# A change to a kernel

A Trainium2 kernel in Tile. Each change is traced through the code before it is run; then its result is given, and at the end why.

## The inputs

From the reference program:

~~~python
D_MODEL = 2048
BATCH = 1
SEQ = 256
DEPTH = 2
N_MIXERS = 2
N_MLSTM = (DEPTH + 1) // 2
N_GDN = DEPTH // 2
CHUNK = 64
EPS = 1e-6
ML_H = 4
ML_DV = D_MODEL // ML_H
ML_DQK = ML_DV // 2
GATE_SOFTCAP = 15.0
GK_H = 16
GV_H = 32
GD_K = 128
GD_V = 128
CONV_K = 4
MEM_LEN = 256
XA_H = 4
XA_DH = 128
D_FF = 4 * D_MODEL
ML_SPLITS = np.cumsum([ML_H * ML_DQK, ML_H * ML_DQK, ML_H * ML_DV, ML_H * ML_DV, ML_H]).tolist()
ML_IN = 2 * ML_H * ML_DQK + 2 * ML_H * ML_DV + 2 * ML_H
GDN_QKV = 2 * GK_H * GD_K + GV_H * GD_V
GDN_SPLITS = np.cumsum([GDN_QKV, GV_H * GD_V, GV_H]).tolist()
GDN_IN = GDN_QKV + GV_H * GD_V + 2 * GV_H
kernel_name = "hybrid_mlstm_gdn_memxattn_sandwich"
_drawn_inputs = setup_inputs
def setup_inputs(seed: int = 0) -> dict:
    key = jax.random.key(seed)
    ks = jax.random.split(key, 24)
    f32 = jnp.float32
    def nrm(k, shape, fan_in):
        return jax.random.normal(k, shape, f32) * (fan_in ** -0.5)
    def gain(k, shape):
        return 1.0 + 0.02 * jax.random.normal(k, shape, f32)
    dt = jnp.exp(jax.random.uniform(ks[20], (N_GDN, GV_H), f32) * (math.log(0.1) - math.log(0.001)) + math.log(0.001))
    return {
        "x": jax.random.normal(ks[0], (BATCH, SEQ, D_MODEL), f32),
        "mem": jax.random.normal(ks[1], (BATCH, MEM_LEN, D_MODEL), f32),
        "norm_g": gain(ks[2], (DEPTH, 6, D_MODEL)),
        "mem_norm_g": gain(ks[3], (D_MODEL,)),
        "w_mem_kv": nrm(ks[4], (D_MODEL, 2 * XA_H * XA_DH), D_MODEL),
        "w_xq": nrm(ks[5], (DEPTH, D_MODEL, XA_H * XA_DH), D_MODEL),
        "w_xo": nrm(ks[6], (DEPTH, XA_H * XA_DH, D_MODEL), XA_H * XA_DH),
        "w_up": nrm(ks[7], (DEPTH, D_MODEL, D_FF), D_MODEL),
        "w_down": nrm(ks[8], (DEPTH, D_FF, D_MODEL), D_FF),
        "mlstm_w_in": nrm(ks[9], (N_MLSTM, D_MODEL, ML_IN), D_MODEL),
        "mlstm_b_gates": jnp.concatenate([0.1 * jax.random.normal(ks[10], (N_MLSTM, ML_H), f32),
                                          3.0 + 3.0 * jax.random.uniform(ks[11], (N_MLSTM, ML_H), f32)], axis=-1),
        "mlstm_head_g": gain(ks[12], (N_MLSTM, ML_H * ML_DV)),
        "mlstm_w_out": nrm(ks[13], (N_MLSTM, ML_H * ML_DV, D_MODEL), ML_H * ML_DV),
        "gdn_w_in": nrm(ks[14], (N_GDN, D_MODEL, GDN_IN), D_MODEL),
        "gdn_conv_w": nrm(ks[15], (N_GDN, CONV_K, GDN_QKV), CONV_K),
        "gdn_a_log": jnp.log(jax.random.uniform(ks[16], (N_GDN, GV_H), f32, 1.0, 16.0)),
        "gdn_dt_bias": dt + jnp.log(-jnp.expm1(-dt)),
        "gdn_norm_g": gain(ks[17], (N_GDN, GD_V)),
        "gdn_w_out": nrm(ks[18], (N_GDN, GV_H * GD_V, D_MODEL), GV_H * GD_V),
    }
def setup_inputs(seed=0):
    import zlib
    import numpy as np
    out = dict(_drawn_inputs(seed))
    spreads = {}
    factors = {}
    for name, (base, spread) in spreads.items():
        noise = np.random.default_rng([zlib.crc32(name.encode()), seed]).standard_normal(out[name].shape)
        drawn = base * np.exp(spread * noise) if base else spread * noise
        out[name] = __import__('jax').numpy.asarray(drawn.astype(out[name].dtype))
    for name, factor in factors.items():
        out[name] = (out[name] * factor).astype(out[name].dtype)
    return out
~~~

## The kernel

This version passes the check below. Parts that the changes do not touch are left out, as marked.

~~~python
from contextlib import ExitStack
import concourse.bass as bass
from concourse import mybir
from concourse.masks import make_identity
from concourse._compat import with_exitstack
F32 = mybir.dt.float32
F32R = mybir.dt.float32r
AF = mybir.ActivationFunctionType
ALU = mybir.AluOpType
AX = mybir.AxisListType
PSUM = bass.MemoryType.PSUM
P = 128
T = 256
D = 2048
KB = D // P
UK = 4
UN = 512
EPS = 1e-6
ML_H, ML_DQK, ML_DV = 4, 256, 512
# ... lines 20 to 31 left out
class Weights:
    def __init__(self, tc, ctx, ahead, bufs):
        self.nc, self.tc = tc.nc, tc
        self.raw = ctx.enter_context(tc.tile_pool(name="wraw", bufs=bufs[0]))
        self.hi = ctx.enter_context(tc.tile_pool(name="whi", bufs=bufs[1]))
        self.lo = ctx.enter_context(tc.tile_pool(name="wlo", bufs=bufs[2]))
        self.plan, self.ready, self.ahead, self.done, self.taken = [], [], ahead, 0, 0
        self.first, self.splits, self.n_pair = 0, None, 0
    def add(self, key, w, k0, kn, n0, nn, tall=False):
        kk, un = (kn, P) if tall else (UK * P, UN)
        for n in range(n0, n0 + nn, un):
            w_n = min(un, n0 + nn - n)
            for k in range(k0, k0 + kn, kk):
                self.plan.append((key, w[k : min(k + kk, k0 + kn), n : n + w_n], None))
    def add_pair(self, key, w, k0, n0, parts, whole):
        src = w[k0 : k0 + 2 * P, n0 : n0 + 2 * UN]
        self.plan += [(key, src, (part, whole)) for part in parts]
# ... lines 49 to 52 left out
    def begin_pair(self, key, src, part, whole):
        nc, i = self.nc, self.done
        nf = 4 if part else 3
        if part == 0:
            self.n_pair += 1
            if whole:
                raw = self.rawp.tile([P, UK, UN], F32, tag=f"xs{self.n_pair % 2}", name=f"rawp{i}")
                rows_ = [raw[:, 0:2, :], raw[:, 2:4, :]]
            else:
                rows_ = [self.raw.tile([P, 2, UN], F32, tag="raw", name=f"raw{i}_{r}") for r in range(2)]
# ... lines 63 to 65 left out
        (rows_, raw), sums = self.rows, self.sums
        hi, lo = [], []
        def split():
            ht = self.hi.tile([P, UK, UN], F32R, tag="hi", name=f"hi{i}")
            lt = self.lo.tile([P, UK, UN], F32R, tag="lo", name=f"lo{i}")
# ... lines 71 to 80 left out
            t = self.tsum.tile([P, UK, UN], F32, tag="tsum", name=f"tsum{i}")
            sums.append(t)
# ... lines 83 to 94 left out
        self.ready.append((key, hi, lo, nf, UN))
        self.done += 1
        return [split]
    def begin(self, place=None):
# ... lines 99 to 101 left out
        key, src, part = self.plan[self.done]
        if part is not None:
            return self.begin_pair(key, src, *part)
        k, n = src.shape
        kb, i = k // P, self.done
        un = UN * UK // kb
        hi, lo, tiles, halves = [], [], [], []
        def take_tiles():
            if place:
                for j in range(kb):
                    for to, t in zip((hi, lo), place(j)):
                        to.append(t)
                return
            tiles.append(self.hi.tile([P, kb, un], F32R, tag="hi", name=f"hi{i}"))
            tiles.append(self.lo.tile([P, kb, un], F32R, tag="lo", name=f"lo{i}"))
# ... lines 117 to 119 left out
        for k0 in range(0, kb, hb):
            raw = self.raw.tile([P, hb, un], F32, tag="raw", name=f"raw{i}_{k0}")
# ... lines 122 to 142 left out
            halves.append(split)
        self.ready.append((key, hi, lo, kb, n))
        self.done += 1
        return halves
    def prefetch(self, n):
        while self.done < min(len(self.plan), self.taken + n):
            for half in self.begin():
                with self.tc.high_priority(offset=self.first):
                    ins = half()
                if self.splits is not None and ins:
                    self.splits.append(ins[1])
    def take(self, key, ahead=None):
        self.prefetch(ahead or self.ahead)
        k, hi, lo, kb, n = self.ready[self.taken]
        assert k == key, (k, key)
# ... lines 158 to 161 left out
def trunk(ctx: ExitStack, tc, x, mem, norm_g, mem_norm_g, w_mem_kv, w_xq, w_xo, w_up, w_down,
# ... lines 163 to 165 left out
    V, S, G, PE = nc.vector, nc.scalar, nc.gpsimd, nc.tensor
    const = ctx.enter_context(tc.tile_pool(name="const", bufs=1))
    ws = Weights(tc, ctx, ahead=3, bufs=(4, 3, 3))
    ws.rawp = const
    acts = ctx.enter_context(tc.tile_pool(name="acts", bufs=1))
    tmp = ctx.enter_context(tc.tile_pool(name="tmp", bufs=2))
    small = ctx.enter_context(tc.tile_pool(name="small", bufs=2))
    ps = ctx.enter_context(tc.tile_pool(name="ps", bufs=1, space=PSUM))
# ... lines 174 to 176 left out
    ws.add("q", w_in, 0, D - UK * P, 0, 512)
    ws.add("gates", w_in, 0, D, 6144, 8, tall=True)
    ws.add("q", w_in, D - UK * P, UK * P, 0, 512)
    v_parts = [(g, j, part) for g in range(2) for j in range(8) for part in range(2)]
    v_after = {}
    for f in range(4, KB):
        ws.add("qk", w_in, 0, D, f * P, P, tall=True)
        v_after[f] = [v_parts.pop(0) for _ in range((3, 3, 2)[(f - 4) % 3])]
# ... lines 185 to 217 left out
    ones = const.tile([P, P], F32, name="ones")
    G.memset(ones, 1.0)
# ... lines 220 to 234 left out
    rows = acts.tile([P, 4, P], F32, tag="h15", name="rows")
# ... lines 236 to 241 left out
    warmed = S.sqrt(warm, ones[:, 0:1])
# ... lines 243 to 246 left out
    def psum(name):
        return ps.tile([P, 512], F32, tag="ps", bufs=3, name=name)
    def acc(name):
        return ps.tile([P, 512], F32, tag="acc", bufs=5, name=name)
    def t256(name, bufs=4):
        return tmp.tile([P, T], F32, tag="t256", bufs=bufs, name=name)
    def feed(tok, c, h, gains, then=None, every=False):
        banks = [psum(f"ltp{kb}") for kb in range(c * 4, c * 4 + 4, 2)]
        for t in range(2):
            for i in range(4):
                PE.transpose(banks[i // 2][:, i % 2 * T + t * P : i % 2 * T + (t + 1) * P],
                             tok[:, t, i * P : (i + 1) * P], ident)
        v, avs = None, []
        for kb, p_ in zip(range(c * 4, c * 4 + 4, 2), banks):
            if then:
                then.pop(0)(v)
            for j in range(2):
                a, v = split_into(h[kb + j], p_[:, j * T : (j + 1) * T], gains(kb + j))
                avs.append((a, v))
        return avs if every else (a, v)
    class Rms:
        def __init__(self, name, n=4):
            self.ss, self.name, self.n = small.tile([P, 2, n], F32, tag=f"ss{n}{name}", name="ss" + name), name, n
        def add(self, src, t, c):
            if self.n == 4:
                junk = tmp.tile([P, 512], F32, tag="pair", bufs=3, name="junk")
            else:
                junk = acts.tile([P, 1024], F32, tag="y0", name="junk")
            return S.activation(junk, src, AF.Square, accum_out=self.ss[:, t, c : c + 1])
        def sums(self):
            r = small.tile([P, 2], F32, tag="s" + self.name, name="s" + self.name)
            V.tensor_reduce(r, self.ss, AX.X, ALU.add)
            return r
        def rstd(self):
            r = self.sums()
            rsqrt(r, r, 1.0 / D, eps_t)
            return r
    def split_into(dst, src, scale=None):
        if scale is None:
            a = S.copy(dst[:, 0:T], src)
            return a, V.tensor_tensor(dst[:, T:], src, dst[:, 0:T], ALU.subtract)
        a = S.activation(dst[:, 0:T], src, AF.Copy, scale=scale)
        return a, V.scalar_tensor_tensor(dst[:, T:], src, scale, dst[:, 0:T], ALU.mult, ALU.subtract)
    def add_square(sums, src, first, eng):
        if first:
            S.activation(sums, src, AF.Square)
        else:
            sq = t256("sq")
            S.activation(sq, src, AF.Square)
            eng.tensor_tensor(sums, sums, sq, ALU.add)
    def token_sums(parts, name):
        p_ = psum(name)
        for i, s_ in enumerate(parts):
            for t in range(2):
                PE.matmul(p_[:, 2 * t : 2 * t + 2], s_[:, t * P : (t + 1) * P], ones[:, 0:2], start=(i == 0 and t == 0),
                          stop=(i == len(parts) - 1), skip_group_check=True)
        return p_[:, 0:4:2]
    def rsqrt(dst, src, scale, bias):
        S.activation(dst, src, AF.Sqrt, bias=bias, scale=scale)
        V.reciprocal(dst, dst)
    def spread(dst, col0, col1):
        for t, c in enumerate((col0, col1)):
            PE.matmul(dst[:, t * P : (t + 1) * P], c.to_broadcast([P, P]), ident, start=True, stop=True)
    class Bank:
        def __init__(self, t, wide):
            self.t, self.wide = t, wide
    def extra_unit(tag, t0):
        def place(j):
            if not isinstance(tag, str):
                return [tag.tile([P, 384], F32R, name=f"xw{i}{j}") for i in range(2)]
            return [acts.tile([P, UN], F32R, tag=f"{tag}{t0 + 4 * i + j}", name=f"xw{tag}{i}{j}") for i in range(2)]
        return ws.begin(place)
    def prod_feat(key, srcs, n_fb, evac, wide=True, before=None, lead=None, apart=None, begun=None):
        nk = len(srcs)
        by_token = lambda ap, t: ap.rearrange("p (h t x) -> p h t x", h=2, t=2)[:, :, t, :]
        for c0 in range(0, n_fb, 4):
            nf = min(4, n_fb - c0)
            accs, k, last_t = None, 0, first_m if begun else None
            if lead and c0 == 0:
                accs = [acc(f"{key}{f}") for f in range(nf)]
                units = [ws.take(key, 1) for _ in range(2)]
                for t in range(2):
                    for i, (hi, lo, kb, n) in enumerate(units):
                        for j in (0, 2, 1, 3):
                            s_ = srcs[i * UK + j]
                            for f in range(nf):
                                PE.matmul(by_token(accs[f], t), hi[j][:, f * P : (f + 1) * P], by_token(s_, t),
                                          start=(t == 0 and i == 0 and j == 0), stop=False, skip_group_check=True)
                        for j in range(UK if t else 0):
                            for f in range(nf):
                                PE.matmul(accs[f][:, T:], lo[j][:, f * P : (f + 1) * P], srcs[i * UK + j][:, 0:T],
                                          start=False, stop=False, skip_group_check=True)
                        lead.between(t * 2 + i)
                k = 2 * UK
            while k < nk:
                if before:
                    before(k // UK)
                hi, lo, kb, n = ws.take(key, 1 if begun and k < 3 * UK else None)
                fw = min(P, n)
# ... lines 346 to 352 stand in the diff
                        for part in range(2):
                            for j in (j0, j0 + 1):
                                for f in range(nf):
                                    m = PE.matmul(accs[f][:, T if part else 0 :], (hi, lo)[part][j][:, f * P : (f + 1) * P],
                                                  srcs[k + j][:, 0 : T if part else 2 * T], start=(k + j + part == 0),
                                                  stop=False, skip_group_check=True)
                                    if last_t:
                                        behind(m, last_t)
                        if j0 == 0:
                            last_t = begun(k // UK, m)
                    order = []
                for f, j in order:
                    a, kk = accs[f], k + j
                    wh, wl = hi[j][:, f * P : f * P + fw], lo[j][:, f * P : f * P + fw]
                    if wide:
                        m = PE.matmul(a[:fw], wh, srcs[kk][:, :], start=(kk == 0), stop=False, skip_group_check=True)
                        if apart:
                            short = PE.matmul(psum("apart")[:, 0:P], ident, ones, start=True, stop=True)
                            behind(short, apart)
                            behind(m, short)
                            apart = None
                        PE.matmul(a[:fw, T:], wl, srcs[kk][:, 0:T], start=False, stop=(kk == nk - 1),
                                  skip_group_check=True)
                    else:
                        PE.matmul(a[:fw, 0:T], wh, srcs[kk][:, 0:T], start=(kk == 0), stop=False)
                        PE.matmul(a[:fw, 0:T], wh, srcs[kk][:, T:], start=False, stop=False)
                        PE.matmul(a[:fw, 0:T], wl, srcs[kk][:, 0:T], start=False, stop=(kk == nk - 1))
                k += kb
            for f in range(nf):
                evac(c0 + f, Bank(accs[f], wide))
    def prod_tall(key, srcs, n_fb, evac, ahead=None, then=None, wide=False):
        for f in range(n_fb):
            hi, lo, nk, n = ws.take(key, ahead)
            a = acc(f"{key}{f}")
            for k in range(nk):
                if wide:
                    PE.matmul(a, hi[k], srcs[k][:, :], start=(k == 0), stop=False, skip_group_check=True)
                    m = PE.matmul(a[:, T:], lo[k], srcs[k][:, 0:T], start=False, stop=(k == nk - 1),
                                  skip_group_check=True)
                    continue
                m = PE.matmul(a[:, 0:T], hi[k], srcs[k][:, 0:T], start=(k == 0), stop=False)
                for o in (then or {}).get(k, ()):
                    behind(m, o)
                PE.matmul(a[:, 0:T], hi[k], srcs[k][:, T:], start=False, stop=False)
                m = PE.matmul(a[:, 0:T], lo[k], srcs[k][:, 0:T], start=False, stop=(k == nk - 1))
            evac(f, Bank(a, wide))
        return m
    def prod_few(key, srcs):
        hi, _, nk, n = ws.take(key)
        a = acc(key)
        for k in range(nk):
            PE.matmul(a[: 2 * n], hi[k][:, : 2 * n], srcs[k][:, :], start=(k == 0), stop=(k == nk - 1))
        d = join(Bank(a, True), key, 2 * n)
        two = small.tile([2 * n, n], F32, tag="two" + key, bufs=1, name="two" + key)
        V.tensor_tensor(two, ident[: 2 * n, 0:n], ident[: 2 * n, n : 2 * n], ALU.add)
        p_ = psum(key + "p")
        for t in range(2):
            PE.matmul(p_[:, t * n : (t + 1) * n], d[: 2 * n, t * P : (t + 1) * P], two, start=True, stop=True)
        return p_[:, 0 : 2 * n].rearrange("p (t n) -> p t n", t=2)
    def prod_tok(key, srcs, n_ch, evac, after=None, post=None, start=None, free=None, split=False):
        nk = len(srcs)
        steps = [(c, k) for c in range(n_ch) for k in range(0, nk, UK)]
        accs, units, end = {}, {}, [None]
        def fetch(i):
            c, k = steps[i]
            if k == 0:
                if start:
                    start(c)
                for t in range(2):
                    accs[c, t] = acc(f"{key}{c}_{t}")
            units[i] = ws.take(key, 2 if i == 0 and nk == UK else None)
        def run(i, t, j0=0, j1=UK):
            c, k = steps[i]
            hi, lo, kb, n = units[i]
            a = accs[c, t]
            for j in range(j0, j1):
# ... lines 429 to 433 left out
        def done(i, t):
            c, k = steps[i]
            if k + UK == nk:
                evac(c, t, accs[c, t])
        pairs, i = [], 0
        while i < len(steps):
            two = i == len(steps) - 2 and (post or split)
            pairs.append((i, i + 1) if two else (i,))
            i += len(pairs[-1])
        for p_ in pairs:
# ... lines 444 to 454 left out
            if post and last:
# ... lines 456 to 458 left out
                if nk > UK:
                    for half in post.units.pop():
                        half()
                    post.units.append(ws.begin())
                post.units.append(ws.begin())
            for t in range(2):
                for i in p_:
                    if t and i == p_[-1] and last and post:
                        run(i, t, 0, UK // 2)
                        post.ahead()
                        run(i, t, UK // 2)
# ... lines 470 to 472 left out
            if after:
                for i in p_:
                    after(steps[i][1] // UK)
# ... lines 476 to 510 left out
    def new_h(n=KB):
        return [acts.tile([P, 2 * T], F32R, tag=f"h{k}", name=f"h{k}") for k in range(n)]
    def new_u(n=KB):
        return [acts.tile([P, 2 * T], F32R, tag=f"u{k}", name=f"u{k}") for k in range(n)]
    def spread_sb(r, name):
        p_ = psum(name)
        spread(p_, r[:, 0:1], r[:, 1:2])
        b = acts.tile([P, T], F32, tag="rb", bufs=2, name="rb")
        S.copy(b, p_[:, 0:T])
        return b
    class Scales:
# ... lines 522 to 524 left out
        def tok(self):
            if "tok" not in self.made:
                self.made["tok"] = self.rstd()
            return self.made["tok"]
        @property
        def row(self):
            if "row" not in self.made:
                self.made["row"] = spread_sb(self.tok, self.name + "_rb")
            return self.made["row"]
    class Post:
        def __init__(self, l, s, nxt, bias=None, warm=False, early=False, y=None):
            self.l, self.s, self.nxt, self.bias, self.g, self.r = l, s, nxt, bias, {}, {}
            self.warm, self.added, self.last_a, self.last_v, self.first = warm, None, None, None, None
            self.y = y or [acts.tile([P, 2, 512], F32, tag=f"y{c}", name=f"y{c}") for c in range(4)]
# ... lines 539 to 542 left out
        def load_gain(self, ch):
            if self.early:
                self.g[ch] = acts.tile([P, 512], F32, tag=f"u{12 + ch}", name=f"g{ch}")
            else:
                self.g[ch] = tmp.tile([P, 512], F32, tag="gain", name=f"g{ch}")
            src = norm_g[self.l : self.l + 1, self.s, ch * 512 : (ch + 1) * 512]
            (nc.gpsimd if self.early else nc.sync).dma_start(self.g[ch], src.to_broadcast([P, 512]))
# ... lines 550 to 552 left out
        def take(self, ch, t, a, plus=False):
# ... lines 554 to 565 left out
            if ch == 3:
                r = self.r[t] = small.tile([P, 1], F32, tag=f"rpost{t}", name="rpost")
                S.activation(r, self.rms.ss[:, t, 3:4], AF.Sqrt, bias=self.pre[t], scale=1.0 / D)
                self.invert = lambda: V.reciprocal(r, r)
# ... lines 570 to 599 left out
        def half(self, ch, t):
            banks = [psum(f"lth{ch}") for _ in range(2)]
            for i in (0, 2, 1, 3):
                PE.transpose(banks[i // 2][:, i % 2 * P : (i % 2 + 1) * P], xk[ch][:, t, i * P : (i + 1) * P], ident)
            for i in (0, 2, 1, 3):
                kb = ch * 4 + i
                if t == 0:
                    self.h[kb] = acts.tile([P, 2 * T], F32R, tag=f"h{kb}", name=f"h{kb}")
# ... lines 608 to 611 left out
        def both(self, ch):
            self.h[ch * 4 : ch * 4 + 4] = [acts.tile([P, 2 * T], F32R, tag=f"h{kb}", name=f"h{kb}")
# ... lines 614 to 671 left out
    mtok = [acts.tile([P, 2, 512], F32, tag=f"y{c}", name=f"mtok{c}") for c in range(4)]
# ... lines 673 to 675 left out
    def squares(rms, tok, c, after):
        for t in range(2):
            behind(rms.add(tok[c][:, t, :], t, c), after)
# ... lines 679 to 689 left out
    small_d(bg, mlstm_b_gates[0:1].to_broadcast([P, 8]))
    def warm_up(n, other=None):
        for _ in range(n):
            m = PE.matmul(idle[:, 0:P], ident, ones, start=True, stop=True)
# ... lines 694 to 698 left out
    cps = psum("cps")
    behind(PE.transpose(cps[:, 0:KB], mrows, ident[:KB, :KB]), warmed)
    V.tensor_copy(cols[:, COL_MEM : COL_MEM + KB], cps[:, 0:KB])
    def columns(i0, i1):
        cps = psum("cps")
# ... lines 704 to 706 left out
    mh, h0 = new_u(), new_h(15)
# ... lines 708 to 717 left out
    def mem_chunk(c, other=None):
        banks = [psum(f"mtp{c}") for _ in range(2)]
# ... lines 720 to 725 left out
        for i in range(4):
            k = c * 4 + i
            chain(*split_into(mh[k], banks[i % 2][:, i // 2 * T : (i // 2 + 1) * T], cols[:, COL_MEM + k : COL_MEM + k + 1]))
            if i % 2:
                chain(*first.pop(0)())
                splits.append(last[1])
# ... lines 732 to 748 left out
    h0 += [acts.tile([P, 2 * T], F32R, tag="h15", name="h15")]
# ... lines 750 to 757 left out
    def h_forms(h):
# ... lines 759 to 763 left out
        s_ = tmp.tile([P, 4, P], F32, tag="gain", name="ssum")
        if j < 4:
            hl = acts.tile([P, 2, 4, P], F32R, tag=f"y{j}", name=f"s{j}")
            h_, l_ = hl[:, 0], hl[:, 1]
        else:
            h_, l_ = (acts.tile([P, 4, P], F32R, tag=f"u{2 * j + i}", name=f"s{j}_{i}") for i in range(2))
# ... lines 770 to 775 left out
        forms.append((h_, l_))
# ... lines 777 to 781 left out
    def ev_vm(c, t, a):
        if t == 0:
            rm.append(mrms.rstd())
# ... lines 785 to 788 left out
    V.tensor_tensor(kmT, kmT, rm_b[:, None, :].to_broadcast([P, XA_H, T]), ALU.mult)
# ... lines 790 to 793 left out
    def x_rest(c):
        if todo:
            k, t = todo.pop(0)
            xrms.add(xk[k][:, t, :], t, k)
    def mlstm(sc, h, rms, before):
        rs = Scales(rms.rstd, "ml")
        qk = [acts.tile([P, 2, T], F32, tag=f"u{f}", name=f"qk{f}") for f in range(8)]
        def ev_qk(f, s_, a):
            d, h_ = qk[f][:, s_, :], t256("h_qk")
            with tc.high_priority(offset=URGENT):
                S.copy(d, a[:, 0:T])
                S.copy(h_, a[:, T:])
            return nc.gpsimd.dma_start(d, h_, accum_op=ALU.add)
        vs = {}
        def keep_v(g, banks, part):
            if part == 0:
                vs.update((2 * g + i, sc.tile([P, 2, 512], F32, tag="v", bufs=4, name="v")) for i in range(2))
                vs["m"] = [tmp.tile([P, 512], F32, tag="pair", bufs=3, name=f"m{i}") for i in (1, 6, 7)]
            (c11, c21), (c12, c22) = ([vs[2 * g + i][:, t, :] for t in range(2)] for i in range(2))
            m1, m6, m7 = vs["m"]
            to = (m1, c11, c12, c22, m6, m7, c21)
            for i in ((0, 1, 2), (3, 4, 5, 6))[part]:
                vs["last"] = S.activation(to[i], banks[i], AF.Copy, scale=-1.0 if i == 6 else 1.0)
            if part:
                for d, a in ((m6, m1), (c11, m1), (m7, m6), (c12, m6), (c12, c22), (c22, m7), (c21, m7)):
                    if g:
                        V.tensor_tensor(d, d, a, ALU.add)
                    else:
                        rest.append((d, a))
        rest = []
        block = lambda k, t: (h[k][:, t * P : (t + 1) * P], h[k][:, T + t * P : T + (t + 1) * P])
        form = lambda i, j: tuple(s_[:, i, :] for s_ in forms[j])
        raw_gates = []
        def first_q(n):
            before(n)
            if n > 1:
                h_forms(h)
            if n == 3:
                raw_gates.append(prod_few("gates", h))
        prod_feat("q", h, 4, lambda f, b: ev_qk(f, 0, b.t), before=first_q)
        gz = small.tile([P, 2, 8], F32, tag="gz", name="gz")
        p_ = raw_gates.pop()
        for t in range(2):
            V.scalar_tensor_tensor(gz[:, t, :], p_[:, t, :], rs.tok[:, t : t + 1], bg, ALU.mult, ALU.add)
        th = small.tile([P, 2, 8], F32, tag="gz2", name="th")
        S.activation(th, gz, AF.Tanh, scale=1.0 / CAP)
        ig, e, u, um, lf = (small.tile([P, 2, 4], F32, tag=f"mg{i}", name=f"mg{i}") for i in range(5))
        V.tensor_scalar(ig, th[:, :, 0:4], CAP, None, ALU.mult)
        S.activation(e, th[:, :, 4:8], AF.Exp, scale=-CAP)
        V.tensor_scalar(u, e, 1.0, None, ALU.add)
        V.tensor_scalar(um, u, -1.0, None, ALU.add)
        V.reciprocal(um, um)
        S.activation(lf, u, AF.Ln)
        V.tensor_tensor(lf, lf, e, ALU.mult)
        V.scalar_tensor_tensor(lf, lf, -1.0, um, ALU.mult, ALU.mult)
        for f in range(4, KB):
            hi, lo, nk, _ = ws.take("qk")
            a = psum("qk")
            for k in range(nk):
                PE.matmul(a, hi[k], h[k][:, :], start=(k == 0), stop=False, skip_group_check=True)
            for k in range(nk):
                PE.matmul(a[:, T:], lo[k], h[k][:, 0:T], start=False, stop=(k == nk - 1), skip_group_check=True)
            joined = ev_qk(f % 8, f // 8, a)
            for _ in range(2 if f == 11 else 1):
                if rest:
                    d, a = rest.pop(0)
                    behind(nc.gpsimd.dma_start(d, a, accum_op=ALU.add), joined)
            for g, j, part in v_after[f]:
                if (j, part) == (0, 0):
                    banks = [acc(f"m{i}") for i in range(5)] + [psum(f"m{i}") for i in range(5, 7)]
                hi, lo, nf, _ = ws.take("v")
                if part == 0:
                    lhs = [block(2 * j, 0), block(2 * j + 1, 0), form(3, j)]
                else:
                    lhs = [form(0, j), form(1, j), form(2, j), block(2 * j + 1, 1)]
                for i in range(nf):
                    (sh, sl), a = lhs[i], banks[3 * part + i]
                    PE.matmul(a, sh, hi[i], start=(j == 0), stop=False)
                    PE.matmul(a, sh, lo[i], start=False, stop=False)
                    PE.matmul(a, sl, hi[i], start=False, stop=(j == 7))
                if j == 7:
# ... lines 875 to 882 stand in the diff
            V.tensor_scalar(l0[:, P:], ones, lf[:, 0, hd : hd + 1], None, ALU.mult)
            V.tensor_scalar(l1, tri_le, lf[:, 1, hd : hd + 1], None, ALU.mult)
            ep = psum("ep")
            PE.matmul(ep[:, 0:P], tri_gt, l0[:, 0:P], start=True, stop=False, skip_group_check=True)
            PE.matmul(ep[:, P : 2 * P], tri_gt, l1, start=False, stop=False, skip_group_check=True)
            PE.matmul(ep[:, 2 * P : 3 * P], tri_gt, l0[:, P:], start=False, stop=False, skip_group_check=True)
            PE.matmul(ep[:, 2 * P : 3 * P], ones, l1, start=False, stop=True, skip_group_check=True)
            dm = sc.tile([P, 3, P], F32, tag="dm", name="dm")
            for blk, st in ((0, 0), (1, 1), (2, 0)):
                S.activation(dm[:, blk, :], ep[:, blk * P : (blk + 1) * P], AF.Exp, bias=ig[:, st, hd : hd + 1])
            for blk in range(2):
                V.tensor_tensor(dm[:, blk, :], dm[:, blk, :], tri_le, ALU.mult)
            sp = psum("sp")
            for blk, st, tt in ((0, 0, 0), (1, 1, 1), (2, 0, 1)):
                for f in range(2):
                    PE.matmul(sp[:, blk * P : (blk + 1) * P], qk[hd * 2 + f][:, 1, st * P : (st + 1) * P],
                              qk[hd * 2 + f][:, 0, tt * P : (tt + 1) * P], start=(blk == 0 and f == 0),
                              stop=(f == 1), skip_group_check=True)
            pm_ = sc.tile([P, 3, P], F32, tag="pm", bufs=4, name="pm")
# ... lines 902 to 926 stand in the diff
            v = vs[hd]
            for t in range(2):
                behind(S.activation(v[:, t, :], v[:, t, :], AF.Copy, scale=rs.tok[:, t : t + 1]), vs["last"])
            for f in range(4):
                c = f * P
                np_ = psum("np")
                PE.matmul(np_[:, 0:T], v[:, 0, c : c + P], pm[hd][:, 0:3:2, :], start=True, stop=False,
                          skip_group_check=True)
                PE.matmul(np_[:, P:T], v[:, 1, c : c + P], pm[hd][:, 1, :], start=False, stop=True,
                          skip_group_check=True)
# ... lines 937 to 943 stand in the diff
            V.tensor_tensor(cb, cb, rd_, ALU.mult)
            cp = psum("cp")
            spread(cp, cb[:, 0:1], cb[:, 1:2])
            for f in range(4):
                c = COL_HEAD + hd * 4 + f
                V.scalar_tensor_tensor(num[hd][:, f, :], num[hd][:, f, :], cols[:, c : c + 1], cp[:, 0:T],
                                       ALU.mult, ALU.mult)
        y = new_u()
        def ev_o(f, a):
            d = join(a, "o")
            V.tensor_tensor(d, d, rs.row, ALU.mult)
            S.activation(d, d, AF.Sigmoid)
            V.tensor_tensor(d, d, num[f // 4][:, f % 4, :], ALU.mult)
            split_into(y[f], d)
# ... lines 958 to 964 stand in the diff
        return y, Post(0, 1, (0, 2))
    def out_proj(key, y, post, free, plus=False, more=None):
        post.more = more
        prod_tok(key, y, 4, lambda ch, t, a: post.take(ch, t, a, plus), post=post, free=free)
        return post.advance()
    def cross(sc, l, lead):
        h, rms = lead.h, lead.x_rms
        rs = small.tile([P, 2], F32, tag="rs", name="rs")
        kmT = sc.tile([P, XA_H, T], F32, bufs=1, name="kmT")
        nc.gpsimd.dma_start(kmT.rearrange("p h m -> p (h m)"), km_d)
        vm = sc.tile([P, 2, 512], F32, bufs=1, name="vm")
        nc.gpsimd.dma_start(vm.rearrange("p m d -> p (m d)"), vm_d)
        prs, sums, soft, then = [], [], [], {}
        def scales(c):
            if c == 3:
                rt = rms.rstd()
                V.tensor_scalar(rs, rt, XA_DH ** -0.5, None, ALU.mult)
                S.activation(warm, rt[:, 0:1], AF.Exp)
        def ev_q(f, b):
            qT = sc.tile([P, T], F32, tag="xq", name="xq")
            join(b, "xq", dst=qT)
            sp = psum("xs")
            for t in range(2):
                m = PE.matmul(sp[:, t * T : (t + 1) * T], qT[:, t * P : (t + 1) * P], kmT[:, f, :], start=True, stop=True)
            then[4 * f + 2] = [m]
            mx = small.tile([P, 2], F32, tag="mx", name="mx")
            V.tensor_reduce(mx, sp.rearrange("p (t m) -> p t m", t=2), AX.X, ALU.max)
            V.scalar_tensor_tensor(mx, mx, -1.0, rs, ALU.mult, ALU.mult)
            pr = sc.tile([P, 2, T], F32, tag="pr", bufs=4, name="pr")
            sm = small.tile([P, 2], F32, tag="sm", name="sm")
            for t in range(2):
                a = S.activation(pr[:, t, :], sp[:, t * T : (t + 1) * T], AF.Exp, bias=mx[:, t : t + 1],
                                 scale=rs[:, t : t + 1], accum_out=sm[:, t : t + 1])
            sums.append(sm)
            V.reciprocal(sm, sm)
            for t in range(2):
                v = V.tensor_scalar(pr[:, t, :], pr[:, t, :], sm[:, t : t + 1], None, ALU.mult)
            prs.append(pr)
            soft.append((a, v))
        prod_feat("xq", h, XA_H - 1, ev_q, before=scales, lead=lead)
        o = new_u(XA_H)
        def attend(f):
            tp = psum("xt")
            for m in range(2):
                for t in range(2):
                    PE.transpose(tp[:, m * T + t * P : m * T + (t + 1) * P], prs[f][:, t, m * P : (m + 1) * P], ident)
            prT = sc.tile([P, 2, T], F32, tag="prT", name="prT")
            S.copy(prT, tp.rearrange("p (m t) -> p m t", m=2))
            op = psum("xop")
            for m in range(2):
                PE.matmul(op[:, 0:T], vm[:, m, f * P : (f + 1) * P], prT[:, m, :], start=(m == 0), stop=(m == 1))
            return split_into(o[f], op[:, 0:T])
        done = [attend(f) for f in range(XA_H - 1)]
        prod_tall("xq", h, 1, lambda f, a: ev_q(XA_H - 1, a), ahead=1, then=then)
        for halves, others in ((lead.units[1][1:], soft[0]), (ws.begin(), done[1])):
            for half in halves:
                for ins, other in zip(half(), others):
                    behind(ins, other)
        attend(XA_H - 1)
        S.sqrt(warm, sums[-1][:, 0:1])
        return out_proj("xo", o, Post(l, 3, (l, 4), warm=True, early=True), (("h", 8), ("u", 4)))
    def mlp_bias(rms):
        s2 = small.tile([P, 2], F32, tag="s2", name="s2")
        V.tensor_scalar(s2, rms.sums(), 1.0 / D, EPS, ALU.mult, ALU.add)
        V.scalar_tensor_tensor(s2, s2, EPS, s2, ALU.mult, ALU.mult)
        return s2
    class Half:
        made, late = 0, []
        def __init__(self, mp, par, combine, by_dma=True):
            self.mp, self.combine, self.by_dma, self.forms = mp, combine, by_dma, []
            self.u = [acts.tile([P, 2 * T], F32R, tag=f"u{par * FK + k}", name=f"u{par * FK + k}") for k in range(FK)]
        def evac(self, f, b):
            if f % 4 == 0:
                self.full = self.mp.tile([P, 4, T], F32, tag="u32", bufs=2, name="u32")
            full, h_ = self.full[:, f % 4, :], t256("h_up")
            with tc.high_priority(offset=URGENT):
# ... lines 1041 to 1047 left out
            Half.late.append((self, f, self.full))
# ... lines 1049 to 1062 left out
        def combos(self, half, all_):
# ... lines 1064 to 1067 left out
            h_, l_ = (acts.tile([P, 4, 2, P], F32R, tag=f"y{2 + n}", name=f"s{n}") if i == 2 else
# ... lines 1069 to 1076 left out
            self.forms.append((h_, l_))
# ... lines 1078 to 1083 left out
    def mlp(l, lead):
        mp_stack = ExitStack()
        mp = ws.tsum = mp_stack.enter_context(tc.tile_pool(name="mp", bufs=1))
        h = lead.h
        Half.made = 0
        cur = Half(mp, 0, True, False)
        prod_feat("up", h, FK, cur.evac, lead=lead)
# ... lines 1091 to 1093 left out
        def store(i, n, st):
            pending.append((i, n, st))
        def send(count, after=None, copied=None):
# ... lines 1097 to 1107 left out
        def keep(i, tiles, tag=None):
            n = len(tiles)
            if tag:
                st = acts.tile([P, 2, 512], F32, tag=tag, name="kept")
# ... lines 1112 to 1127 left out
        def keep_plain(ch, t, a):
            st = tmp.tile([P, 1, 512], F32, tag="pair", bufs=3, name="kept")
            if (ch, t) == (0, 1):
                S.activation(st[:, 0, :], a, AF.Copy, scale=-1.0)
                minus.append(st)
# ... lines 1133 to 1135 left out
            if t and ch:
                V.tensor_tensor(minus[0], minus[0], st, ALU.add)
                store(13, 1, minus.pop())
# ... lines 1139 to 1156 left out
            one, two = (tmp.tile([P, 512], F32, tag="gain", name=f"m{i}") for i in (1, 6))
# ... lines 1158 to 1169 left out
            m7 = tmp.tile([P, 512], F32, tag="gain", name="m7")
# ... lines 1171 to 1175 left out
        def new_y(g):
            return [acts.tile([P, 2, 512], F32, tag=f"y{2 * g + ch}", name=f"y{2 * g + ch}") for ch in range(2)]
        y = {}
        for c in range(NQ - 1):
            full, half, end = c in FULL, c == FULL[-1] + 1, c == NQ - 2
            nxt = Half(mp, (c + 1) % 2, not end, not end)
            for f in range(FK):
                hi, lo, nk, _ = ws.take("up")
                a = psum("up")
# ... lines 1185 to 1207 left out
                if j == 0 and parts[0] == 0:
                    banks = [acc(f"m{i}") for i in range(5)] + [psum(f"m{i}") for i in range(5, 7)]
# ... lines 1210 to 1237 left out
        post.bias = mlp_bias(lead.x_rms)
# ... lines 1239 to 1248 left out
    def softplus(z, n):
        a, e, u, m, r = (acts.tile([P, 2, n], F32, tag=f"u{8 + i}", name="sp_" + nm) for i, nm in enumerate("aeumr"))
# ... lines 1251 to 1257 left out
        V.reciprocal(r, r)
# ... lines 1259 to 1263 left out
    def gdn(g0, lead):
        h, rms = lead.h, lead.x_rms
# ... lines 1266 to 1273 left out
        rs = Scales(rms.rstd, "gd")
        nrk = g0.tile([P, 2, GK_H], F32, name="nrk")
        bq = g0.tile([P, 2, GK_H], F32, name="bq")
        def conv(ch, a, dst):
# ... lines 1278 to 1280 left out
            padded.append(V.tensor_tensor(pad[:, 3:], d, rs.row, ALU.mult))
# ... lines 1282 to 1288 left out
        def prod_v(c):
            vts[c] = [acts.tile([P, 2, T], F32, tag=f"u{c % 2 * 2 + i}", name=f"vT{c}_{i}") for i in range(2)]
            return prod_tall("gv", h, 4, lambda f, a: conv(32 + c * 4 + f, a, vts[c][f // 2][:, f % 2, :]),
                             wide=c not in steps)
        def store_v(c):
            for t in range(2):
                vp = psum("vp")
                for f in range(4):
                    PE.transpose(vp[:, f * P : (f + 1) * P], vts[c][f // 2][:, f % 2, t * P : (t + 1) * P], ident)
                o_ = acts.tile([P, 512], F32, tag=f"u{14 + t}", name=f"v4_{c}_{t}")
# ... lines 1299 to 1302 left out
        with tc.tile_pool(name="gd1", bufs=1) as sc:
            dtb = sc.tile([P, 32], F32, name="dtb")
            nc.scalar.dma_start(dtb, gdn_dt_bias[0:1].to_broadcast([P, 32]))
            na = sc.tile([P, 32], F32, name="na")
            nc.scalar.dma_start(na, gdn_a_log[0:1].to_broadcast([P, 32]))
            z = sc.tile([P, 2, 64], F32, name="ab_z")
            def gates():
                p_ = prod_few("ab", h)
                for t in range(2):
                    V.tensor_scalar(z[:, t, 0:32], p_[:, t, 0:32], rs.tok[:, t : t + 1], -1.0, ALU.mult, ALU.mult)
                    V.scalar_tensor_tensor(z[:, t, 32:64], p_[:, t, 32:64], rs.tok[:, t : t + 1], dtb, ALU.mult, ALU.add)
# ... lines 1314 to 1319 left out
                p_ = psum("suf")
# ... lines 1321 to 1324 left out
                cumr = acts.tile([32, 2 * P], F32, tag="u13", name="cumr")
# ... lines 1326 to 1335 left out
            def load_rows(grp):
                rows_of[grp] = []
                for tt in range(2):
                    r_ = acts.tile([P, 4, P], F32, tag=f"u{8 + grp % 2 * 2 + tt}", name="grow")
                    src = g_d[grp * 4 : grp * 4 + 4, tt * P : (tt + 1) * P]
                    nc.gpsimd.dma_start(r_, src.unsqueeze(0).to_broadcast([P, 4, P]))
                    rows_of[grp].append(r_)
            def decays(grp):
                dm = [acts.tile([P, 2, 3, P], F32, tag=f"y{grp % 2 * 2 + i}", name="gdm") for i in range(2)]
                gr = rows_of.pop(grp)
# ... lines 1346 to 1358 left out
            def prod_q(c):
                def ev(f, a):
                    if f == 0:
                        qks[c] = [acts.tile([P, 2, T], F32, tag=f"u{(c % 2) * 4 + i}", name=f"gqk{c * 4 + i}")
# ... lines 1363 to 1366 left out
                else:
                    prod_feat("gq", h, 4, ev, lead=lead)
                    behind(S.activation(na, na, AF.Exp), lead.last_a)
            def prod_k(c):
                prod_tall("gk", h, 4, lambda f, a: conv(16 + c * 4 + f, a, qks[c][f][:, 0, :]), wide=True)
            def norms(c):
                sp = psum("l2")
                for i in range(4):
                    sq = acts.tile([P, 2, T], F32, tag=f"u{12 + i % 2}", name="l2sq")
                    S.activation(sq, qks[c][i], AF.Square)
                    for a_ in range(2):
                        for t in range(2):
                            o_ = (((a_ * 2 + t) * 4) + i) * 2
                            PE.matmul(sp[:, o_ : o_ + 2], sq[:, a_, t * P : (t + 1) * P], ones[:, 0:2], start=True, stop=True)
# ... lines 1381 to 1386 left out
            def pairs(grp):
                dm = decays(grp)
                at = g0.tile([P, 6, 4, P], F32, tag="at", name="at")
                for kh in range(2):
# ... lines 1391 to 1393 left out
                    p0, p1 = psum("g0"), psum("g1")
# ... lines 1395 to 1402 left out
                    for v2 in range(2):
                        hh = kh * 2 + v2
                        V.tensor_tensor(at[:, :, hh, :].rearrange("p (a b) i -> p a b i", a=2), gm,
                                        dm[kh][:, v2, :, :][:, None, :, :].to_broadcast([P, 2, 3, P]), ALU.mult)
# ... lines 1407 to 1413 left out
            def early_z(c):
                def ev(ch, t, a):
                    o_ = acts.tile([P, 512], F32, tag=f"u{14 + t}", name="zst")
                    S.activation(o_, a, AF.Silu, scale=rs.tok[:, t : t + 1])
# ... lines 1418 to 1433 left out
            p_ = psum("rkT")
# ... lines 1435 to 1439 left out
        with tc.tile_pool(name="gd2", bufs=1) as sc:
            def solve():
# ... lines 1442 to 1444 left out
                tn = [acts.tile([P, 32, 32], F32, tag=f"y{2 + i}", name="tnt") for i in range(2)]
                clear = G.memset(tm, 0.0)
                G.memset(tm.rearrange("p s c i -> p s (c i)")[:, :, 0:1024:33], 1.0)
                work = g0.tile([P, 2560], F32, tag="at", name="solve_w")
# ... lines 1449 to 1453 left out
                behind(V.tensor_tensor(am, am, rki.to_broadcast([P, 2, 32, 32]), ALU.mult), after)
                for s in range(31):
                    n, w = 31 - s, s + 1
                    p_ = pv[:, :, 0 : w * n].rearrange("p s (c i) -> p s c i", i=n)
                    m = V.tensor_tensor(p_, tm[:, :, 0:w, s : s + 1].to_broadcast([P, 2, w, n]),
                                        am[:, :, s : s + 1, s + 1 :].to_broadcast([P, 2, w, n]), ALU.mult)
# ... lines 1460 to 1468 left out
            for c in range(2, 8):
                prod_v(c)
                n = steps.get(c, 0)
# ... lines 1472 to 1478 left out
        with tc.tile_pool(name="gd3", bufs=1) as sc:
# ... lines 1480 to 1484 left out
            ab = g0.tile([P, 6, 4, P], F32, tag="at", name="ab")
# ... lines 1486 to 1511 left out
            def core(grp, zs, ys):
                if grp + 1 < GV_H // 4:
                    load(grp + 1)
                vt, tf, tn = vs.pop(grp), tfs[grp % 2], tns[grp % 2]
# ... lines 1516 to 1519 left out
                np_ = psum("np")
# ... lines 1521 to 1527 left out
                for c2 in range(2):
                    V.tensor_tensor(na_[q2[c2]].rearrange("p (t k i) -> p t k i", t=2, k=2),
                                    np_[q2[c2], 0:T].rearrange("p (t k i) -> p t k i", t=2, k=2),
                                    nrk[q2[c2], :, grp * 2 : grp * 2 + 2].unsqueeze(3).to_broadcast([32, 2, 2, 64]),
                                    ALU.mult)
                xp, lead_ = psum("xp"), None
# ... lines 1534 to 1546 left out
                np_ = psum("np")
                xp = psum("xp")
# ... lines 1549 to 1554 left out
                V.tensor_tensor(na_[half[1]].rearrange("p (t k i) -> p t k i", t=2, k=2),
                                np_[half[1]].rearrange("p (t k i) -> p t k i", t=2, k=2),
                                nrk[half[1], :, grp * 2 : grp * 2 + 2].unsqueeze(3).to_broadcast([64, 2, 2, P]), ALU.mult)
# ... lines 1558 to 1563 left out
                for tt in range(2):
                    if tt == 1:
                        cp = psum("cp")
# ... lines 1567 to 1575 left out
                    wp = psum("wp")
# ... lines 1577 to 1582 left out
                for tt in range(2):
                    op = psum("op")
# ... lines 1585 to 1592 left out
                    ops.append(op)
                load_ab(grp + 1, 1)
                for tt in range(2):
                    sv = ss[:, tt, :].rearrange("p (k v) -> p k v", k=2)
                    V.scalar_tensor_tensor(sv, sv, 1.0 / 128, bq[:, tt, grp * 2 : grp * 2 + 2].unsqueeze(2).to_broadcast(
                        [P, 2, 2]), ALU.mult, ALU.add)
                S.sqrt(ss, ss)
                V.reciprocal(ss, ss)
# ... lines 1601 to 1605 left out
                tps, lead_ = [psum("otp") for _ in range(2)], None
# ... lines 1607 to 1613 left out
            def gate(g4):
                zs = acts.tile([P, 2, 512], F32, tag=f"y{g4 % 2}", name="zs")
                prod_tok("gz", h, 1, lambda ch, t, a: S.activation(zs[:, t, :], a, AF.Silu, scale=rs.tok[:, t : t + 1]))
                return zs
            y = new_u()
# ... lines 1619 to 1627 left out
            def later(ch):
                core(4 + ch, zss.pop(4 + ch), y2[ch * 4 : ch * 4 + 4])
# ... lines 1630 to 1632 left out
    for l in range(2):
        if l == 0:
            with tc.tile_pool(name="ml", bufs=2) as sc:
                y, post = mlstm(sc, h0, xrms, x_rest)
            ts_stack.close()
        else:
            ws.first = 400
            with tc.tile_pool(name="g0", bufs=1) as g0:
                y, post = gdn(g0, lead)
            ws.first = 0
        with tc.tile_pool(name="wx", bufs=1) as wx:
            key, free = (("g_out", (("u", 8), ("u", 0))), ("m_out", (("h", 8), ("u", 0))))[l == 0]
            lead = out_proj(key, y, post, free, l == 1, wx)
            with tc.tile_pool(name="xa", bufs=2) as sc:
                lead = cross(sc, l, lead)
        lead = mlp(l, lead)
# ... lines 1649 to 1651 left out
def kernel(**inputs):
# ... lines 1653 to 1658 left out
    for name in _INS:
        a = np.ascontiguousarray(inputs[name])
        arrays[f"in_{name}"] = a
        args.append(nc.dram_tensor(f"in_{name}", a.shape, mybir.dt.from_np(a.dtype), kind="ExternalInput").ap())
    args.append(nc.dram_tensor("out_x", inputs["x"].shape, F32, kind="ExternalOutput").ap())
# ... lines 1664 to 1667 left out
~~~

## The check

Each version is built for the chip and then run in the instruction-level simulator with its race detector on. The run must end, and the outputs must be finite and agree with the reference within bounds. A version can fail by a data race, a semaphore race, a deadlock, NaN or inf, wrong values, a read of memory that it has not written, or a refusal by the build. The simulator fills memory that was never written with NaN and refuses most reads of bytes that still belong to an earlier tile. Tile gives a tile its slot at its first write; tiles of one tag take their slots in the order in which the code first writes them, while other ready work may be reordered; a deadlock over slots is found when the kernel is built.

## Change 1, to the kernel above

~~~diff
--- before.py
+++ after.py
@@ -346,7 +346,7 @@
                 if accs is None:
                     accs = [acc(f"{key}{c0 + f}") for f in range(nf)]
                 order = [(f, j) for f in range(nf) for j in range(kb)]
-                if c0 == 0 and k == (2 * UK if lead else 0):
+                if c0 == 0 and k == (2 * UK if lead else 0) and key != "o":
                     order = [(f, j) for j in range(kb) for f in range(nf)]
                 if begun:
                     for j0 in (0, 2):
@@ -875,8 +875,9 @@
                     keep_v(g, banks, part)
             if len(forms) < 8:
                 h_forms(h)
-        pm = []
-        for hd in range(ML_H):
+        pm, rds = {}, {}
+        rq = sc.tile([P, 2], F32, tag="rq", bufs=1, name="rq")
+        def head_in(hd):
             l0 = t256("l0")
             l1 = sc.tile([P, P], F32, tag="l1", name="l1")
             V.tensor_scalar(l0[:, 0:P], tri_le, lf[:, 0, hd : hd + 1], None, ALU.mult)
@@ -902,25 +903,21 @@
             for blk, st in ((0, 0), (1, 1), (2, 0)):
                 V.scalar_tensor_tensor(pm_[:, blk, :], sp[:, blk * P : (blk + 1) * P], rs.tok[:, st : st + 1],
                                        dm[:, blk, :], ALU.mult, ALU.mult)
-            pm.append(pm_)
-        dp = psum("dp")
-        for hd in range(ML_H):
+            pm[hd] = pm_
+            dp = psum("dp")
             for t, blks in ((0, (0,)), (1, (2, 1))):
                 for i, b in enumerate(blks):
-                    c = (hd * 2 + t) * 2
-                    PE.matmul(dp[:, c : c + 2], pm[hd][:, b, :], ones[:, 0:2], start=(i == 0), stop=(i == len(blks) - 1))
-        rd = sc.tile([P, 8], F32, tag="rd", bufs=1, name="rd")
-        nd = sc.tile([P, 8], F32, tag="nd", bufs=1, name="nd")
-        rq = sc.tile([P, 2], F32, tag="rq", bufs=1, name="rq")
-        V.tensor_scalar(rq, rs.tok, ML_DQK ** -0.5, None, ALU.mult)
-        to_q = rq[:, None, :].to_broadcast([P, ML_H, 2])
-        by_head = lambda a: a.rearrange("p (h t) -> p h t", t=2)
-        V.tensor_tensor(by_head(nd), by_head(dp[:, 0:16:2]), to_q, ALU.mult)
-        V.tensor_scalar(rd, nd, -1.0, None, ALU.mult)
-        V.tensor_tensor(rd, rd, nd, ALU.max)
-        V.tensor_scalar(rd, rd, 1.0, None, ALU.max)
-        V.reciprocal(rd, rd)
-        V.tensor_tensor(by_head(rd), by_head(rd), to_q, ALU.mult)
+                    PE.matmul(dp[:, 2 * t : 2 * t + 2], pm_[:, b, :], ones[:, 0:2], start=(i == 0), stop=(i == len(blks) - 1))
+            if hd == 0:
+                V.tensor_scalar(rq, rs.tok, ML_DQK ** -0.5, None, ALU.mult)
+            rd = rds[hd] = sc.tile([P, 2], F32, tag="rd", name="rd")
+            nd = sc.tile([P, 2], F32, tag="nd", name="nd")
+            V.tensor_tensor(nd, dp[:, 0:4:2], rq, ALU.mult)
+            V.tensor_scalar(rd, nd, -1.0, None, ALU.mult)
+            V.tensor_tensor(rd, rd, nd, ALU.max)
+            V.tensor_scalar(rd, rd, 1.0, None, ALU.max)
+            V.reciprocal(rd, rd)
+            V.tensor_tensor(rd, rd, rq, ALU.mult)
         num = [acts.tile([P, 4, T], F32, tag=f"y{k}", name=f"num{k}") for k in range(4)]
         def head_out(hd):
             hs = sc.tile([P, T], F32, tag="hs", name="hs")
@@ -937,7 +934,7 @@
                 S.copy(num[hd][:, f, :], np_[:, 0:T])
                 add_square(hs, num[hd][:, f, :], f == 0, V)
             cb = sc.tile([P, 2], F32, tag="cb", name="cb")
-            rd_ = rd[:, hd * 2 : hd * 2 + 2]
+            rd_ = rds.pop(hd)
             V.tensor_tensor(cb, token_sums([hs], "hs"), rd_, ALU.mult)
             V.tensor_tensor(cb, cb, rd_, ALU.mult)
             rsqrt(cb, cb, 1.0 / ML_DV, eps_t)
@@ -958,7 +955,9 @@
         def heads(_):
             n = len(turns)
             turns.append(n)
-            if n % 4 == 0:
+            if n == 1 or n in (4, 8, 12):
+                head_in(n // 4)
+            if n == 2 or n in (5, 9, 13):
                 head_out(n // 4)
         turns = []
         prod_feat("o", h, KB, ev_o, before=heads)
~~~

### Trace

1. The diff, in order.
 - Hunk 1: with `key != "o"`, the first unit of product "o" uses feature-major `order`. It touches the four `acc` banks only.
 - Hunk 2: the loop over heads becomes `head_in(hd)`; `pm` becomes a dict, and `rq` is made earlier (`bufs=1`, [P, 2]).
 - Hunk 3: `dp` moves into `head_in`, one PSUM tile (tag `ps`) per head; `rd` and `nd` become [P, 2] tiles with the pool's two slots.
 - Hunk 4: `rd_ = rds.pop(hd)`.
 - Hunk 5: `heads` calls `head_in` at n = 1, 4, 8, 12 and `head_out` at n = 2, 5, 9, 13. It moves the reads of `qk` (tags u0 to u7), `l0` (tag t256) and the banks `ep`, `sp`, `dp` into product "o".

2. Hunk 1. There are `KB` = 16 features in groups of four and four units of K per group, so `before` runs 16 times. In group 0, unit 0 the order was j-major and is now f-major. Each bank still gets its `start=(kk == 0)` matmul first, because j = 0 comes first within each f. Four banks of the five `acc` slots are live. No bank loses an accumulation start, so the sums are unchanged.

3. Hunk 3, values. Are the `dp` groups sound? For t = 0 one matmul writes columns 0:2 with start and stop. For t = 1 a start clears the bank's written-bits and then the second matmul adds on columns 2:4. The Trainium skill's PSUM page states that a `first_mm` clears bits and not data, so the finished columns 0:2 stay. `dp[:, 0:4:2]` reads columns 0 and 2, one per t, a [P, 2] operand with one PSUM input beside `rq` in SBUF. `nd`, `rd` and `rq` are all [P, 2]. Legal and complete.

4. Names. `rq` is written in `head_in(0)` at n = 1, before any later read. `rds[0]` is written at n = 1 and popped at n = 2; `rds[1]` at 4 and 5; `rds[3]` at 12 and 13. At most one is pending, with two slots. `pm[hd]` is set before `head_out(hd)` reads it, in a tag with four slots. `num[f // 4]` for features 0 to 3 is first read after n = 3, when `head_out(0)` has been issued; features 12 to 15 come after n = 15, and `head_out(3)` at n = 13. The name order holds.

5. PSUM count. `head_in` takes `ep`, `sp`, `dp` in turn from tag `ps` with three slots, and each is read by work of the same call. The "o" banks are in tag `acc`. Taken alone, the banks turn over.

6. Buffers of the moved reads. The matmuls into `sp` read `qk[hd * 2 + f]`, and `qk` is `acts.tile(... tag=f"u{f}")`, where `acts` has `bufs=1`. Who takes those slots next? `y = new_u()` makes tiles of tags u0 to u15, and `ev_o` writes `split_into(y[f], d)`. Formerly all four heads had read `qk` before product "o" began. Now `ev_o` of group g is written before `head_in(g + 1)`.

7. First trip. After n = 3, `ev_o(0)` to `ev_o(3)` write y[0] to y[3], in u0 to u3. Tiles qk[0] and qk[1] were last read in `head_in(0)` at n = 1, so u0 and u1 can be released. Tiles qk[2] and qk[3] have a reader in `head_in(1)` at n = 4, later in the code. So y[2] and y[3] must wait for that head's `sp` matmuls. Is this already a cycle? Their products `d` stay alive, but `d` of features 0 and 1 is released. The work of `head_in(1)` does not read y, and other ready work may be reordered ahead of the blocked writes. If `d` is in t256 (step 9), two of four slots remain for `l0`. The group 0 conflict alone can be scheduled around.

8. Middle trip. After n = 7, `ev_o(4)` to `ev_o(7)` write y[4] to y[7], in u4 to u7. Tiles qk[4] and qk[5] are read by `head_in(2)` at n = 8; qk[6] and qk[7] by `head_in(3)` at n = 12. All four `y` writes are now blocked at once, and all four `d` tiles stay alive, since each is read by its own `split_into(y[f], d)`: an S copy into y and then a V subtraction.

9. What must `head_in(2)` do? Its first line is `l0 = t256("l0")`, tag t256, four slots. The body of `join`, which supplies `d`, is left out, so its tag is not shown. `d` is a [P, T] float32 tile, the shape that `t256` exists for, and `ev_o` passes no `dst`, whereas `cross` passes `dst=qT` to use its own tile. If `d` is a t256 tile, features 4 to 7 hold all four slots, and `l0` is behind them in the tag's order.

10. Can the `sp` matmuls run without `l0`? They read only `qk`, but `sp` is a tile of tag `ps`, and `ep = psum("ep")` is first written before it in the code. The first write of `ep` is `PE.matmul(ep[:, 0:P], tri_gt, l0[:, 0:P], ...)`, which needs `l0`. First writes of one tag keep code order, so `sp` cannot pass `ep`.

11. The ring: `l0` waits for a t256 slot; that slot waits for `split_into(y[4], d)`; y[4] waits for u4, held by qk[4]; qk[4] waits for the `sp` matmuls of `head_in(2)`; those wait for `ep`, and `ep` waits for `l0`. The same ring goes through y[5], and y[6], y[7] wait still longer, for `head_in(3)`. Reordering of ready work does not open it, because each link is a slot release, a data dependency or the order within a tag.

12. Would a different tag for `d` open it? With a separate tag, `head_in(2)` could get `l0`, release u4 and u5, and the wait would dissolve as in step 7 unless that tag ran short later. The hidden line therefore carries some doubt. The last trip adds nothing: y[8] to y[15] lie in u8 to u15, which no `qk` tile holds.

13. Other outcomes. A race or a stale read through u2 to u7 would need y to receive its slot while `qk` still has readers, and Tile orders the slot's reuse after the release. NaN or wrong values have no source in steps 2 to 4. No pool grows by a size that matters.

14. Weighing. The fault met first is the slot ring between u4 to u7, t256 and `ps`, found when the kernel is built. The printed lines show the moved `qk` reads behind the `y` writes with certainty; only the tag of `d` is inferred. The forecast is a deadlock.

Verdict before the run: it deadlocks (chance of passing: 9 in 100).

### Result

The version deadlocked.

~~~text
DeadlockException: Deadlock detected!
Tile g2_3730 (needed by I-3731, InstDMACopy from kernel.py::549) is waiting for a slot of tag 'gain' of pool 'tmp' (bufs=2); all of that tag's slots are held by g0_3576, g1_3578.
Tile u4_2385 (needed by I-2958, InstTensorCopy from kernel.py::286) is waiting for a slot of tag 'u4' (without tag= or offset=, a tile's tag is its name) of pool 'acts' (bufs=1); all of that tag's slots are held by qk4_771.
Tile u5_2386 (needed by I-2967, InstTensorCopy from kernel.py::286) is waiting for a slot of tag 'u5' (without tag= or offset=, a tile's tag is its name) of pool 'acts' (bufs=1); all of that tag's slots are held by qk5_772.
Tile j_o_2980 (needed by I-2981, InstTensorTensor from kernel.py::488) is waiting for a slot of tag 't256' of pool 'tmp' (bufs=4); all of that tag's slots are held by h_o_2978, j_o_2953, j_o_2962, j_o_2971.
Tile u6_2387 (needed by I-2976, InstTensorCopy from kernel.py::286) is waiting for a slot of tag 'u6' (without tag= or offset=, a tile's tag is its name) of pool 'acts' (bufs=1); all of that tag's slots are held by qk6_773.
Tile o12_3328 (needed by I-3332, InstMatmult from kernel.py::368) is waiting for a slot of tag 'acc' of pool 'ps' (bufs=5); all of that tag's slots are held by o10_3038, o11_3039, o7_2747, o8_3036, o9_3037.
Tile hi72_3413 (needed by I-3415, InstTensorCopy from kernel.py::141) is waiting for a slot of tag 'hi' of pool 'whi' (bufs=3); all of that tag's slots are held by hi69_3163, hi70_3205, hi71_3322.
Tile raw74_0_3493 (needed by I-3494, InstDMACopy from kernel.py::122) is waiting for a slot of tag 'raw' of pool 'wraw' (bufs=4); all of that tag's slots are held by raw72_0_3409, raw72_2_3411, raw73_0_3451, raw73_2_3453.
If the tiles on a line above must be live at the same time, raise bufs= for their tag or give some of them another tag.
  line 1663, in kernel: with tile.TileContext(nc) as tc:
~~~

## Trying a fix

Steps 8 to 11 found this: u4_2385, u5_2386 and u6_2387 wait on qk4_771, qk5_772 and qk6_773, while j_o_2953, j_o_2962, j_o_2971 and h_o_2978 fill t256. The repair must write heads 0 and 1 by n = 3, heads 2 and 3 by n = 7.

~~~diff
--- before.py
+++ after.py
@@ -956,6 +956,6 @@
             n = len(turns)
             turns.append(n)
-            if n == 1 or n in (4, 8, 12):
-                head_in(n // 4)
+            if n < 8 and n % 2:
+                head_in(n // 2)
             if n == 2 or n in (5, 9, 13):
                 head_out(n // 4)
~~~

The calls now fall at n = 1, 3, 5, 7, so every reader of qk[0] to qk[7] precedes the y write that takes its slot. New lifetimes: rds holds heads 1 and 2 at n = 5, then 2 and 3 after n = 7, which fits two slots because head_out(1) is written at n = 5. The four pm slots suffice. A fault hidden behind the ring in left-out lines remains the main risk. Chance of passing: 88 in 100.

The patched version passed the check.

The pass confirms that the ring is gone; the patched version was not run on a chip. The patch cures the fault. It gives up `head_in` of heads 2 and 3 in groups 2 and 3. The cause's "must write heads 0 and 1 by n = 3" is too strong: the failing version wrote head 1 at n = 4, and the message shows no wait for u2 or u3. No run shows either that head 3 must be written as early as n = 7. Giving `l0` its own tag is another place, not run.

## Why change 1 failed

The rule is Tile's slot rule, which the message bears out: a slot is reused only after the last reader of the tile that holds it, and tiles of one tag are first written in code order. A late reader that needs a slot held by the blocked writers' inputs therefore closes a ring.

Before the change, the loop over heads stood ahead of product "o", so every `qk` reader preceded the first `ev_o`.

On a chip. The build stops while the instructions are being ordered, so no program exists and nothing reaches a chip.

The trace in hindsight. The forecast was right, by the real cause. Steps 6, 9 and 10 decided it, with the parts of steps 8 and 11 that are not corrected below.

Step 8 is false in "all four `y` writes are now blocked at once, and all four `d` tiles stay alive": three y tiles (u4 to u6) wait and three `d` tiles are alive. The fourth slot is h_o_2978's, and feature 7's j_o_2980 has none. Step 11 inherits this: y[7] is not yet waiting, and `l0` stands behind j_o_2980.

Step 9's tag for `d` was inferred from left-out lines; the message confirms t256. Step 12's separate-tag case is not run. Step 7's reading that group 0 alone can be scheduled around agrees with the message, which lists no wait for u2 or u3.

To carry over. When a change moves readers of a tile behind the writes of a later tile that must take its slot, check whether those readers need a slot that the blocked writers' inputs hold, or one that a tile ahead of them in the same tag is waiting for. Count every temporary in flight, helper tiles included.
